# A change to a kernel

A Trainium2 kernel in Tile for eight cores. Each change is traced through the code before it is run; then its result is given, and at the end why.

## The inputs

From the reference program:

~~~python
D_MODEL = 1024
BATCH = 1
SEQ = 2048
DEPTH = 1
CHUNK = 64
EPS = 1e-6
HG_WIDTH = D_MODEL // 2
HG_DK = 128
HG_DV = 128
HG_HEADS = HG_WIDTH // HG_DK
RW_WIDTH = D_MODEL - HG_WIDTH
RW_HEAD = 64
RW_HEADS = RW_WIDTH // RW_HEAD
RW_DECAY_LORA = 64
RW_A_LORA = 64
RW_GATE_LORA = 128
RW_GN_EPS = 64e-5
HG_COLS = 4 * HG_WIDTH
RW_COLS = 3 * RW_WIDTH + RW_DECAY_LORA + RW_A_LORA + RW_GATE_LORA
IN_COLS = HG_COLS + RW_COLS
D_FF = ((8 * D_MODEL // 3 + 255) // 256) * 256
kernel_name = 'hymba_hgrn2_rwkv7_hybrid_block'
_drawn_inputs = setup_float32
def setup_float32(seed: int = 0) -> dict:
    key = jax.random.key(0)
    ks = jax.random.split(key, 24)
    f32 = jnp.float32
    nrm = lambda k, shape, s: jax.random.normal(k, shape, f32) * s
    return {
        'x': jax.random.normal(ks[0], (BATCH, SEQ, D_MODEL), f32),
        'norm1_w': 1.0 + nrm(ks[1], (DEPTH, D_MODEL), 0.05),
        'w_in': nrm(ks[2], (DEPTH, D_MODEL, IN_COLS), D_MODEL ** -0.5),
        'hg_lower_bounds': nrm(ks[3], (DEPTH + 1, HG_WIDTH), 0.1),
        'hg_norm_w': 1.0 + nrm(ks[4], (DEPTH, HG_WIDTH), 0.05),
        'rw_mix': jax.random.uniform(ks[5], (DEPTH, RW_COLS), f32),
        'rw_w0': jax.random.uniform(ks[6], (DEPTH, RW_WIDTH), f32, -5.0, -0.5),
        'rw_w2': nrm(ks[7], (DEPTH, RW_DECAY_LORA, RW_WIDTH), 0.1 * RW_DECAY_LORA ** -0.5),
        'rw_a0': nrm(ks[8], (DEPTH, RW_WIDTH), 0.5),
        'rw_a2': nrm(ks[9], (DEPTH, RW_A_LORA, RW_WIDTH), 0.5 * RW_A_LORA ** -0.5),
        'rw_g2': nrm(ks[10], (DEPTH, RW_GATE_LORA, RW_WIDTH), RW_GATE_LORA ** -0.5),
        'rw_k_k': 0.85 + nrm(ks[11], (DEPTH, RW_WIDTH), 0.05),
        'rw_k_a': 1.0 + nrm(ks[12], (DEPTH, RW_WIDTH), 0.05),
        'rw_r_k': nrm(ks[13], (DEPTH, RW_HEADS, RW_HEAD), 0.1),
        'rw_ln_w': 1.0 + nrm(ks[14], (DEPTH, RW_WIDTH), 0.05),
        'rw_ln_b': nrm(ks[15], (DEPTH, RW_WIDTH), 0.02),
        'w_out': nrm(ks[16], (DEPTH, D_MODEL, D_MODEL), D_MODEL ** -0.5),
        'norm2_w': 1.0 + nrm(ks[17], (DEPTH, D_MODEL), 0.05),
        'ffn_w1': nrm(ks[18], (DEPTH, D_MODEL, D_FF), D_MODEL ** -0.5),
        'ffn_w3': nrm(ks[19], (DEPTH, D_MODEL, D_FF), D_MODEL ** -0.5),
        'ffn_w2': nrm(ks[20], (DEPTH, D_FF, D_MODEL), D_FF ** -0.5),
        'final_norm_w': 1.0 + nrm(ks[21], (D_MODEL,), 0.05),
    }
def setup_float32(seed=0):
    import zlib
    import numpy as np
    out = dict(_drawn_inputs(seed))
    spreads = {}
    factors = {'hg_lower_bounds': 8.0,
     'hg_norm_w': 2.844,
     'rw_w2': 8.0,
     'rw_k_k': 3.921,
     'rw_k_a': 2.761,
     'rw_ln_w': 3.086,
     'rw_ln_b': 7.759,
     'norm2_w': 2.686}
    for name, (base, spread) in spreads.items():
        noise = np.random.default_rng([zlib.crc32(name.encode()), seed]).standard_normal(out[name].shape)
        drawn = base * np.exp(spread * noise) if base else spread * noise
        out[name] = __import__('jax').numpy.asarray(drawn.astype(out[name].dtype))
    for name, factor in factors.items():
        out[name] = (out[name] * factor).astype(out[name].dtype)
    return out
def setup_inputs():
    return {k: jnp.asarray(v).astype(jnp.bfloat16) for k, v in setup_float32(0).items()}
~~~

## The kernel

This version passes the check below. Parts that the changes do not touch are left out, as marked.

~~~python
import itertools
import math
import ml_dtypes
import numpy as np
import concourse.bass as bass
from concourse import mybir
from concourse.libnrt import PhysicalAddress, get_dma_mask_from_physical, logical_to_physical_core_id
AF = mybir.ActivationFunctionType
OP = mybir.AluOpType
BF = mybir.dt.bfloat16
F32 = mybir.dt.float32
P = 128
GROUPS = [list(range(8))]
C0 = math.exp(-0.5)
EPS = 1e-6
GN_EPS = 64e-5
def input_shard_spec():
    return {}
def _consts():
    i = np.arange(P)
    eye = np.eye(P)
    blk = (i[:, None] // 64 == i[None, :] // 64).astype(np.float64)
    cols = [eye, blk, eye - blk / 64, blk / 64, np.full((P, P), 1 / 128.0)]
    s, t = (i % 64)[:, None], np.arange(64)[None, :]
    cols += [-(t > s).astype(np.float64), (t >= s).astype(np.float64)]
    cols.append((s == t).astype(np.float64))
    for b in (1, 2, 4, 8, 16, 32):
        cols.append((((t // b) % 2 == 1) & (s // b == t // b - 1)).astype(np.float64))
    return np.concatenate(cols, axis=1).astype(ml_dtypes.bfloat16)
def _select():
    sel = np.zeros((8, 16, 2))
    for c in range(8):
        if c > 0:
            sel[c, c - 1, 0] = 1
        sel[c, 7 + c, 1] = 1
    return sel.astype(ml_dtypes.bfloat16)
def kernel(tc, ins, outs):
    nc = tc.nc
    V, A, G, T = nc.vector, nc.scalar, nc.gpsimd, nc.tensor
# ... lines 40 to 43 left out
    NCON = _consts().shape[1]
    const = tc.alloc_tile_pool(name="const", bufs=1)
    wst = tc.alloc_tile_pool(name="wst", bufs=4)
    main = tc.alloc_tile_pool(name="main", bufs=1)
    segp = tc.alloc_tile_pool(name="segp", bufs=2)
    tmp = tc.alloc_tile_pool(name="tmp", bufs=2)
    psa = tc.alloc_tile_pool(name="psa", bufs=3, space=bass.MemoryType.PSUM)
    psb = tc.alloc_tile_pool(name="psb", bufs=2, space=bass.MemoryType.PSUM)
    def behind(a, b):
        tc.add_manual_dep(a.ins, b.ins.name, mybir.DependencyInfo(mybir.DependencyClass.NoSync, mybir.DependencyReason.DATA), reason="order")
    phase = dict(pre=None, insts=[], ln=False, hg=True)
    def act(out_, in_, func, **kw):
        i = A.activation(out_, in_, func, **kw)
        if func not in (AF.Square, AF.Identity):
            if phase["pre"] is not None:
                behind(i, phase["pre"])
            phase["insts"].append(i)
        return i
    def table(name):
        p = A.preload_act_table_set(name)
        if phase["pre"] is not None:
            behind(p, phase["pre"])
        for i in phase["insts"]:
            behind(p, i)
        phase.update(pre=p, insts=[], ln="log" in name)
    def pa(s, shape, dt=F32, name="pa"):
        return psa.tile(shape, dt, tag=f"a{s}", name=name)
    def pb(shape, dt=F32, name="pb"):
        return psb.tile(shape, dt, tag="b", name=name)
    x = ins["x"][0]
    xs = [main.tile([P, 1024], BF, name=f"x{s}") for s in range(2)]
    xh = tmp.tile([16, 1024], BF, tag="k2", bufs=3, name="xh")
    con = const.tile([P, NCON], BF, name="con")
    sel = const.tile([16, 2], BF, name="sel")
    table("exp_and_others")
    nc.sync.dma_start(out=xs[0][:], in_=x[bass.ds(pid * 128, 128), :])
    nc.scalar.dma_start(out=xs[1][:], in_=x[bass.ds(pid * 128 + 1024, 128), :])
# ... lines 81 to 89 left out
    def param_rows(tile, names, eng, off=0):
        for nm, r in names:
            ap = ins[nm]
            if nm == "rw_r_k":
                src = ap[0].rearrange("(j q) k -> j (q k)", q=2)
            elif nm == "hg_lower_bounds":
                src = ap.rearrange("l (r p) -> (l r) p", p=P)
            else:
                src = ap[0].rearrange("(r p) -> r p", p=P)
            eng.dma_start(out=tile[off:off + r, :], in_=src)
            off += r
    prow1 = const.tile([30, P], BF, name="prow1")
    prow2 = const.tile([40, P], BF, name="prow2")
# ... lines 103 to 105 left out
    def load_win(c0, n, parts=1):
        t = wst.tile([P, 8, 512], BF, tag="w", name="wchunk")
        m = n // parts
        for i in range(parts):
            nc.sync.dma_start(out=t[:, :, i * m:(i + 1) * m], in_=w_in[:, :, c0 + i * m:c0 + (i + 1) * m])
        return t
    HGC = 2048
# ... lines 113 to 116 left out
    w2p = const.tile([P, 512], BF, name="w2p")
    a2p = const.tile([P, 512], BF, name="a2p")
    g2s = const.tile([P, 512], BF, name="g2s")
    nc.scalar.dma_start(out=w2p[0:64, :], in_=ins["rw_w2"][0])
    nc.scalar.dma_start(out=a2p[64:128, :], in_=ins["rw_a2"][0])
    nc.scalar.dma_start(out=g2s[:], in_=ins["rw_g2"][0])
    nhalf = const.tile([P, 1], F32, name="nhalf")
    G.memset(nhalf[:], -0.5)
    c_eps = const.tile([P, 1], F32, name="c_eps")
    G.memset(c_eps[:], EPS)
    c_gn = const.tile([P, 1], F32, name="c_gn")
    G.memset(c_gn[:], GN_EPS)
    c_ln = const.tile([P, 1], F32, name="c_ln")
    G.memset(c_ln[:], 10.0 * math.log(2.0))
    c_lh = const.tile([P, 1], F32, name="c_lh")
    G.memset(c_lh[:], math.log(0.5))
    prm = const.tile([P, 70], F32, name="prm")
# ... lines 134 to 137 left out
    nw2, kkw, kaw, rkw = prm[:, 30:38], prm[:, 38:42], prm[:, 42:46], prm[:, 46:50]
    lnw, lnb, hgn = prm[:, 50:54], prm[:, 54:58], prm[:, 58:62]
    omix = const.tile([P, 14], F32, name="omix")
    V.tensor_scalar(omix[:], mix, -1.0, 1.0, OP.mult, OP.add)
    V.tensor_scalar(prm[:, 22:30], prm[:, 22:30], 0.5, None, OP.mult)
    def rstd_of(src, n, name, pool=None):
        junk = (pool or tmp).tile([P, 1024], BF, tag="k2", bufs=1 if pool else 3, name="junk")
        ss = (pool or tmp).tile([P, 1], F32, tag="ss", bufs=2, name="ss")
        act(junk[0:n, :], src, AF.Square, accum_out=ss[0:n, :])
        ms = (pool or tmp).tile([P, 1], F32, tag="ms", bufs=2, name="ms")
        V.tensor_scalar(ms[0:n, :], ss[0:n, :], 1.0 / 1024, EPS, OP.mult, OP.add)
        rs = (pool or tmp).tile([P, 1], F32, tag="rs", bufs=2, name=name)
        if phase["ln"]:
# ... lines 151 to 156 left out
    hT = main.tile([P, 8, 258], BF, name="hT")
    for s in range(2):
        rs = rstd_of(xs[s][:], P, "rs")
        xn = tmp.tile([P, 1024], BF, tag="k2", bufs=3, name="xn")
        V.tensor_scalar(xn[:], xs[s][:], rs[:], None, OP.mult)
        pt = pb([P, 8, 128], BF)
        for k in range(8):
# ... lines 164 to 166 left out
    xhn = tmp.tile([16, 1024], BF, tag="k2", bufs=3, name="xhn")
    V.tensor_scalar(xhn[:], xh[:], rs[0:16, :], None, OP.mult)
    ph = pb([P, 8, 2])
    for k in range(8):
# ... lines 171 to 174 left out
    rs64 = const.tile([P, 1024], BF, name="rs64")
    G.memset(rs64[:], 1.0)
    G.memset(rs64[:].rearrange("p (a t) -> p a t", t=64)[:, :, 0:1], 0.0)
    last_mm, turn = [None], [0]
    def proj(w, c0, one_tag=False):
        turn[0] += 1
        ps = pa(0, [P, 258]) if one_tag and phase["hg"] else pb([P, 258]) if one_tag or turn[0] % 2 else pa(1, [P, 258])
        for k in range(8):
            last_mm[0] = T.matmul(ps[:], lhsT=w[:, k, c0:c0 + P], rhs=hT[:, k, :], start=k == 0, stop=k == 7)
        v = ps[:].rearrange("p (s t) -> p s t", s=2)
        return v[:, :, 1:129], v[:, :, 0:128]
    def shifted(w, c0, ct, dst, one_tag=False):
        cur, prev = proj(w, c0, one_tag)
        t1 = tmp.tile([P, 2, 128], F32, tag="f1", bufs=3, name="t1")
        act(t1[:], cur, AF.Identity, scale=omix[:, ct:ct + 1])
        V.scalar_tensor_tensor(dst, prev, mix[:, ct:ct + 1], t1[:], OP.mult, OP.add)
    big = lambda name, dt=BF: main.tile([P, 2, 4, 128], dt, name=name)
    b1 = lambda name, shape=(P, 2, 512), dt=BF: tmp.tile(list(shape), dt, tag="b2" if dt == BF else "f2", bufs=5 if dt == BF else 3, name=name)
# ... lines 193 to 195 left out
    vhg = main.tile([P, 2, 512], BF, name="vhg")
    sgm, aT, gT = big("sgm", F32), big("aT"), big("gT")
    kT, rT, vT = big("kT"), big("rT"), big("vT")
    lin = main.tile([P, 2, 128], BF, name="lin")
    l12 = tmp.tile([P, 2, 128], F32, tag="f1", bufs=3, name="l12")
# ... lines 201 to 203 left out
    dg = main.tile([P, 2, 128], BF, name="dg")
    l13 = tmp.tile([P, 2, 128], F32, tag="f1", bufs=3, name="l13")
    shifted(w_lin, 128, 13, l13[:])
    td = tmp.tile([P, 2, 128], F32, tag="f1", bufs=3, name="td")
    act(td[:], l13[:], AF.Tanh, scale=0.5)
    G.tensor_scalar(dg[:], td[:], 0.5, 0.5, OP.mult, OP.add)
    for j in range(4):
        ps = pb([P, 2, 2, 128])
        T.matmul(ps[:, 0], lhsT=w2p[:, j * P:(j + 1) * P], rhs=lin[:], start=True, stop=True)
        T.matmul(ps[:, 1], lhsT=a2p[:, j * P:(j + 1) * P], rhs=lin[:], start=True, stop=True)
        for k, (dst, b) in enumerate(((sgm, w0h), (aT, a0h))):
            ts = tmp.tile([P, 2, 128], F32, tag="f1", bufs=3, name="ts")
            act(ts[:], ps[:, k], AF.Tanh, scale=0.5, bias=b[:, j:j + 1])
            G.tensor_scalar(dst[:, :, j, :], ts[:], 0.5, 0.5, OP.mult, OP.add)
    def late_params():
        pp = pa(0, [P, 40], BF)
        with tc.issue_after(last_mm[0].ins):
            T.transpose(pp[:], prow2[:], ident[0:40, 0:40])
        V.tensor_copy(prm[:, 30:70], pp[:])
        V.tensor_scalar(oka[:], kaw, -1.0, 1.0, OP.mult, OP.add)
        V.tensor_sub(lb[:], prm[:, 62:66], prm[:, 66:70])
        act(lb[:], lb[:], AF.Tanh, scale=0.5)
        V.tensor_scalar(holb[:], lb[:], -0.25, 0.25, OP.mult, OP.add)
        V.tensor_scalar(hlb[:], lb[:], 0.25, 0.75, OP.mult, OP.add)
        V.tensor_scalar(hgnh[:], hgn, 0.5, None, OP.mult)
    oka, lb, holb, hlb, hgnh = (const.tile([P, 4], F32, name=n) for n in ("oka", "lb", "holb", "hlb", "hgnh"))
    def hg_proj():
        w = load_win(512, 512)
        yield
        for h in range(4):
            cur, _ = proj(w, h * P, True)
            t = tmp.tile([P, 2, 128], F32, tag="f1", bufs=3, name="sg")
            act(t[:], cur, AF.Tanh, scale=0.5)
            V.tensor_scalar(sgf[:, :, h, :], t[:], holb[:, h:h + 1], hlb[:, h:h + 1], OP.mult, OP.add)
            G.tensor_scalar(kf[:, :, h, :], sgf[:, :, h, :], -1.0, 1.0, OP.mult, OP.add)
            yield
        w = load_win(0, 512)
        for h in range(4):
            cur, _ = proj(w, h * P, True)
            t = tmp.tile([P, 2, 128], BF, tag="s1", bufs=8, name="sil")
            act(t[:], cur, AF.Tanh, scale=0.5)
            V.scalar_tensor_tensor(qf[:, :, h, :], t[:], 1.0, cur, OP.add, OP.mult)
            yield
        w = load_win(1024, 512)
        for s in range(2):
            ps = pb([P, 512])
            for k in range(8):
                T.matmul(ps[:], lhsT=hT[:, k, 129 * s + 1:129 * s + 129], rhs=w[:, k, :], start=k == 0, stop=k == 7)
            A.copy(vhg[:, s, :], ps[:])
            yield
    def gate_proj(w):
        for j in range(4):
            ps = pa(1, [P, 2, 128])
            T.matmul(ps[:], lhsT=g2s[:, j * P:(j + 1) * P], rhs=dg[:], start=True, stop=True)
            A.copy(gT[:, :, j, :], ps[:])
        yield
        for h in range(4):
            ps = pa(1, [P, 258])
            for k in range(8):
                T.matmul(ps[:], lhsT=w[:, k, h * P:(h + 1) * P], rhs=hT[:, k, :], start=k == 0, stop=k == 7)
                if k in (1, 3, 5) and h > 1:
                    yield
            cur = ps[:].rearrange("p (s t) -> p s t", s=2)[:, :, 1:129]
            t = tmp.tile([P, 2, 128], BF, tag="s1", bufs=8, name="sil")
            act(t[:], cur, AF.Tanh, scale=0.5)
            yield
            V.tensor_scalar(t[:], t[:], 1.0, hgnh[:, h:h + 1], OP.add, OP.mult)
            V.tensor_tensor(gn[:, :, h, :], t[:], cur, OP.mult)
    st = lambda name, shape, dt=BF, n=1: segp.tile(list(shape), dt, tag=name, name=name, bufs=n)
    bdsc = main.tile([P, 2, 4, 128], BF, name="bdsc")
    G.memset(bdsc[:], 0.0)
    hsnd = main.tile([P, 8, 2, 66], BF, name="hsnd")
    G.memset(hsnd[:, :, :, 65:66], 0.0)
    late = {}
    rs64f = rs64[:]
    heads = [(j, q) for j in range(4) for q in range(2)]
    H = lambda n: slice(64 * n, 64 * n + 64)
    hg = {}
    rw = [dict(), dict()]
    def hg_local():
        table("natural_log_exp_and_others")
        lf = b1("lf", (P, 2, 4, 128), F32)
        act(flat(lf[:]), flat(sgf[:]), AF.Ln)
        hb = b1("hb", (P, 2, 4, 128), F32)
        V.tensor_tensor_scan(flat(hb[:]), rs64f, flat(lf[:]), 0.0, OP.mult, OP.add)
        yield
        hbc = cn(hb[:])
        hc = b1("hc", (P, 2, 4, 128), F32)
        G.tensor_tensor(cn(hc[:]), hbc, hbc[:, :, 32:33].to_broadcast([P, 16, 64]), OP.subtract)
        ex, ex2 = b1("ex"), b1("ex2")
        fl3 = lambda t: t[:].rearrange("p s t -> p (s t)")
        act(fl3(ex), flat(hc[:]), AF.Exp, bias=c_lh[:])
        act(fl3(ex2), flat(hc[:]), AF.Exp, scale=-1.0)
        eref, elr, dec = (main.tile([P, 16], F32, name=n) for n in ("eref", "elr", "dec"))
        act(eref[:], hbc[:, :, 32], AF.Exp)
        act(elr[:], cn(hc[:])[:, :, 63], AF.Exp)
        act(dec[:], hbc[:, :, 63], AF.Exp)
        yield
        qe = main.tile([P, 2, 4, 128], BF, name="qe", tag="kT")
        ke = b1("ke", (P, 2, 4, 128))
        V.tensor_tensor(flat(ke[:]), fl3(ex2), flat(kf[:]), OP.mult)
        V.tensor_tensor(flat(qe[:]), fl3(ex), flat(qf[:]), OP.mult)
        keu = b1("keu", (P, 2, 4, 128))
        G.tensor_tensor(cn(keu[:]), cn(ke[:]), elr[:].unsqueeze(2).to_broadcast([P, 16, 64]), OP.mult)
        d4 = dec[:].rearrange("p (s h n) -> p s h n", s=2, h=4)
        for s in range(2):
# ... lines 310 to 313 left out
        for s in range(2):
# ... lines 315 to 323 left out
            ket = tmp.tile([P, 4, 128], BF, tag="s1", bufs=8, name="ket")
            A.copy(ket[:], pst[:])
            yield
            u0 = main.tile([P, 4, 128], BF, name=f"u0_{s}")
            for n in range(2):
# ... lines 329 to 331 left out
                if n == 0:
                    A.copy(u0[:], ps[:])
                else:
                    for h in range(4):
                        V.scalar_tensor_tensor(hsnd[:, 2 * h:2 * h + 2, s, 0:64], u0[:, h, :].rearrange("p (v c) -> p v c", v=2),
                                               dec[:, s * 8 + h * 2 + 1:s * 8 + h * 2 + 2], ps[:, h].rearrange("p (v c) -> p v c", v=2), OP.mult, OP.add)
                yield
            u0s.append(u0)
        eh = main.tile([P, 16], BF, name="eh")
        e2v = lambda t: t[:].rearrange("p (m n) -> p m n", n=2)
# ... lines 342 to 345 left out
        yield
        hg.update(eh=eh, qe=qe, u0=u0s)
    def a2a(dst, src):
        with tc.collective(replica_groups=GROUPS, shared_outs=[dst], sems=1) as cc:
            (sem,) = cc.sems
            inc = cc.remote_dma_broadcast_einops(dst, src, remote_sem=sem, rearrange="R P S F -> S P R F")
            cc.wait_inc(sem, inc, acquire=[dst])
    def hg_exchange():
        hrcv = late["hrcv"] = main.tile([P, 8, 2, 66], BF, name="hrcv", tag="aT")
        a2a(hrcv[:].rearrange("p c s f -> p c (s f)"), hsnd[:].rearrange("p c s f -> p c (s f)"))
    def hg_chain():
        HST = late["HST"] = main.tile([P, 8, 2, 64], BF, name="HST", tag="kf")
        hrcv = late["hrcv"]
        V.memset(HST[:, 0, 0, :], 0.0)
        for k in range(15):
            c, s, c1, s1 = k % 8, k // 8, (k + 1) % 8, (k + 1) // 8
            V.scalar_tensor_tensor(HST[:, c1, s1, :], HST[:, c, s, :], hrcv[:, c, s, 64:65], hrcv[:, c, s, 0:64], OP.mult, OP.add)
            if k % 2 == 0:
                yield
    def hg_return():
        HST, hin = late["HST"], main.tile([P, 8, 2, 64], BF, name="hin", tag="qf")
        late["hin"] = hin
        a2a(hin[:].rearrange("p c s f -> p c (s f)"), HST[:].rearrange("p c s f -> p c (s f)"))
    kraw, kp = big("kraw"), big("kp")
    ew = {}
    def rw_decay():
        cw = b1("cw", (P, 2, 4, 128), F32)
        V.tensor_tensor_scan(flat(cw[:]), rs64f, flat(sgm[:]), 0.0, OP.mult, OP.add)
        cwc = b1("cwc", (P, 2, 4, 128), F32)
        cwv = cn(cw[:])
# ... lines 376 to 379 left out
        e1, e2, e3 = (main.tile([P, 2, 4, 128], BF, name=n) for n in ("e1", "e2", "e3"))
        emid, wc = (main.tile([P, 16], BF, name=n) for n in ("emid", "wc"))
# ... lines 382 to 386 left out
        dgw = main.tile([P, 2, 4, 128], BF, name="dgw")
# ... lines 388 to 390 left out
    def rw_keys():
        for j in range(4):
            V.tensor_scalar(kraw[:, :, j, :], kT[:, :, j, :], kkw[:, j:j + 1], None, OP.mult)
        sq = b1("sq", (P, 2, 4, 128))
        sqi = act(flat(sq[:]), flat(kraw[:]), AF.Square)
        nrm, inv, kkn, bb = b1("nrm", (P, 2, 512), F32), b1("inv"), b1("kkn"), b1("bb")
        for s in range(2):
            ps = pa(s, [P, 512])
            T.matmul(ps[:], lhsT=jones, rhs=sq[:, s].rearrange("p j t -> p (j t)"), start=True, stop=True)
            V.tensor_scalar(nrm[:, s, :], ps[:], 1e-24, None, OP.max)
        yield
        table("natural_log_exp_and_others")
        behind(phase["pre"], sqi)
        for s in range(2):
            act(nrm[:, s, :], nrm[:, s, :], AF.Ln, scale=float(2 ** 20))
            act(inv[:, s, :], nrm[:, s, :], AF.Exp, scale=-0.5, bias=c_ln[:])
        table("exp_and_others")
        b16 = main.tile([P, 4, 2, 2, 512], BF, name="b16", tag="rcv")
        arr, btk, btu, aru = (b16[:, k] for k in range(4))
        sj = lambda t, s: t[:, s].rearrange("p j t -> p (j t)")
        e1l = cn(ew["e1"][:])[:, :, 63]
        for j in range(4):
            V.tensor_scalar(kp[:, :, j, :], aT[:, :, j, :], kaw[:, j:j + 1], oka[:, j:j + 1], OP.mult, OP.add)
        V.tensor_tensor(flat(kp[:]), flat(kp[:]), flat(kT[:]), OP.mult)
        yield
# ... lines 416 to 425 left out
    def rw_recep():
        arr, aru = ew["arr"], ew["aru"]
        for s in range(2):
            V.tensor_tensor(arr[:, s, 1, :], rT[:, s].rearrange("p j t -> p (j t)"), ew["e1"][:, s].rearrange("p j t -> p (j t)"), OP.mult)
            G.tensor_tensor(aru[:, s].rearrange("p a (m t) -> p a m t", t=64), arr[:, s].rearrange("p a (m t) -> p a m t", t=64),
                            ew["emid"][:, 8 * s:8 * s + 8].unsqueeze(1).unsqueeze(3).to_broadcast([P, 2, 8, 64]), OP.mult)
            yield
        brk = ew["brk"] = main.tile([P, 2, 4, 128], BF, name="brk", tag="kraw")
        V.tensor_tensor(flat(brk[:]), flat(rT[:]), flat(kp[:]), OP.mult)
        for j in range(4):
            V.tensor_scalar(brk[:, :, j, :], brk[:, :, j, :], rkw[:, j:j + 1], None, OP.mult)
        yield
    def tokmajor(s, src, dst, scale=None):
        ps = pa(s, [P, 4, 128], BF)
        for j in range(4):
            T.transpose(ps[:, j, :], src[:, j * P:(j + 1) * P], ident)
        pv = ps[:].rearrange("p j (q k) -> p (j q) k", q=2)
        if scale is None:
            A.copy(dst, pv)
        else:
            A.mul(dst, pv, scale)
    def rw_local(s):
        d = rw[s]
        arr, btk = ew["arr"][:, s], ew["btk"][:, s]
        AB, AK = st(f"AB{s}", (P, 8, 2, 64)), st(f"AK{s}", (P, 8, 2, 64))
        mbc = mask_ar.unsqueeze(1).to_broadcast([P, 4, 2, 64])
        def score(k, dst):
            for q in range(2):
                ps = pa(s, [P, 4, 2, 64])
                for j in range(4):
                    for n in range(2):
                        c = slice(j * P + 64 * n, j * P + 64 * n + 64)
                        T.matmul(ps[H(n), j], lhsT=btk[H(q), k, c], rhs=arr[H(q), :, c], start=True, stop=True)
                V.tensor_tensor(dst[:, q::2], ps[:], mbc, OP.mult)
# ... lines 460 to 464 left out
        for b in (1, 2, 4, 8, 16, 32):
            mb[b] = tmp.tile([P, 8, 64], BF, tag=f"mb{s}" if b > 1 else f"Y{s}", bufs=5 if b > 1 else 2, name="mb")
        V.tensor_tensor(mb[1][:], mt, bcl(levs[1]), OP.mult)
        Tt = tmp.tile([P, 8, 64], BF, tag=f"Tt{s}", bufs=2, name="Tt")
        V.tensor_tensor(Tt[:], mb[1][:], bcl(id64), OP.add)
        V.tensor_tensor(mb[2][:], mt, bcl(levs[2]), OP.mult)
        V.tensor_tensor(mb[4][:], mt, bcl(levs[4]), OP.mult)
        for b in (8, 16, 32):
            G.tensor_tensor(mb[b][:], mt, bcl(levs[b]), OP.mult)
        ps = pa(s, [P, 8, 64])
# ... lines 475 to 477 left out
        Tm = tmp.tile([P, 8, 64], BF, tag=f"Tm{s}", bufs=2, name="Tm")
        A.copy(Tm[:], ps[:])
        yield
        fl = lambda t: t[:].rearrange("p h t -> p (h t)")
        for b in (2, 4, 8, 16, 32):
# ... lines 483 to 486 left out
            Y = tmp.tile([P, 8, 64], BF, tag=f"Y{s}", bufs=2, name="Y")
            A.copy(Y[:], ps[:])
            if b == 4:
                score(1, AK)
# ... lines 491 to 497 left out
            Ttn = tmp.tile([P, 8, 64], BF, tag=f"Tt{s}", bufs=2, name="Tt")
            A.copy(Ttn[:], ps[:])
            if b < 32:
                ps = pa(s, [P, 8, 64])
# ... lines 502 to 504 left out
                Tmn = tmp.tile([P, 8, 64], BF, tag=f"Tm{s}", bufs=2, name="Tm")
                V.tensor_tensor(Tmn[:], ps[:], Tm[:], OP.add)
                Tm = Tmn
            Tt = Ttn
            yield
            if b == 2:
                vt, rtk = st(f"vt{s}", (P, 8, 64)), st(f"rtk{s}", (P, 8, 64))
                bht, kht = st(f"bht{s}", (P, 8, 64)), st(f"kht{s}", (P, 8, 64))
                x0 = segp.tile([P, 8, 128], BF, name="x0", tag=f"snd{s}", bufs=1)
                tokmajor(s, vT[:, s].rearrange("p j t -> p (j t)"), vt[:])
                tokmajor(s, ew["aru"][:, s, 0], x0[:, :, 0:64], -1.0)
            if b == 4:
                tokmajor(s, ew["btu"][:, s, 0], bht[:])
                ps = pa(s, [P, 8, 64])
                for h in range(8):
                    for n in range(2):
                        T.matmul(ps[H(n), h], lhsT=AK[H(n), h, 0, :], rhs=vt[H(n), h, :], start=True, stop=True)
                A.copy(x0[:, :, 64:128], ps[:])
            if b == 8:
                tokmajor(s, ew["btu"][:, s, 1], kht[:])
            if b == 16:
                tokmajor(s, ew["aru"][:, s, 1], rtk[:])
        pq = st(f"pq{s}", (P, 8, 128))
        for hh in (0, 4):
            ps = pa(s, [P, 4, 128])
            for h in range(4):
                for n in range(2):
                    T.matmul(ps[H(n), h], lhsT=Tt[H(n), hh + h, :], rhs=x0[H(n), hh + h, :], start=True, stop=True)
            (A.copy if hh == 0 else V.tensor_copy)(pq[:, hh:hh + 4, :], ps[:])
        yield
        snd = segp.tile([P, 8, 192], BF, name="snd", tag=f"snd{s}", bufs=1)
        V.memset(snd[0:64, :, 128:192], 0.0)
        ps = pa(s, [P, 8, 64])
        dv = ew["dgw"][:, s].rearrange("p j (n t) -> p j n t", n=2)
        for q in range(2):
            for n in range(2):
                T.matmul(ps[H(n), q::2, :], lhsT=ident[:, H(q)], rhs=dv[:, :, n, :], start=True, stop=False)
            for j in range(4):
                for n in range(2):
                    h = 2 * j + q
                    T.matmul(ps[H(n), h], lhsT=pq[H(n), h, 0:64], rhs=bht[H(n), h, :], start=False, stop=j == 3)
        A.copy(snd[:, :, 0:64], ps[:])
        ps = pa(s, [P, 8, 64])
        for h in range(8):
            for n in range(2):
                T.matmul(ps[H(1 - n), h], lhsT=bht[H(n), h, :], rhs=pq[H(n), h, 64:128], start=True, stop=False)
                T.matmul(ps[H(1 - n), h], lhsT=kht[H(n), h, :], rhs=vt[H(n), h, :], start=False, stop=True)
        V.tensor_copy(snd[:, :, 64:128], ps[:])
        ps = pa(s, [P, 8, 64])
        for q in range(2):
            T.matmul(ps[64:128, q::2, :], lhsT=ident[:, H(q)], rhs=dv[:, :, 0, :], start=True, stop=False)
            for j in range(4):
                h = 2 * j + q
                T.matmul(ps[64:128, h], lhsT=bht[0:64, h, :], rhs=pq[0:64, h, 0:64], start=False, stop=j == 3)
        A.copy(snd[64:128, :, 128:192], ps[64:128])
        d["snd"] = snd
        yield
        ps = pa(s, [P, 8, 64])
        for h in range(8):
            for n in range(2):
                T.matmul(ps[H(n), h], lhsT=pq[H(n), h, 0:64], rhs=AB[H(n), h, 1, :], start=True, stop=False)
                T.matmul(ps[H(n), h], lhsT=rtk[H(n), h, :], rhs=ident[H(n), H(n)], start=False, stop=True)
        rh = segp.tile([P, 8, 64], BF, name="rh", tag=f"bht{s}", bufs=1)
        A.copy(rh[:], ps[:])
        ps = pa(s, [P, 512])
        T.matmul(ps[:], lhsT=jones, rhs=ew["brk"][:, s].rearrange("p j t -> p (j t)"), start=True, stop=True)
        bv = st(f"bv{s}", (P, 4, 128))
        V.tensor_tensor(bv[:], ps[:].rearrange("p (a t) -> p a t", a=4), vT[:, s], OP.mult)
        d.update(rh=rh, bv=bv, pq=pq, AB=AB, AK=AK, vt=vt)
        yield
    ST = [main.tile([P, 9, 64], BF, name=f"ST{s}") for s in range(2)]
    def rw_exchange(s):
        rcv = st(f"rcv{s}", (P, 8, 192))
        a2a(rcv[:], rw[s]["snd"][:])
        rw[s]["rcv"] = rcv
    def rw_chain(s):
        rcv = rw[s]["rcv"]
        lo, hi = slice(0, 64), slice(64, 128)
        if s == 0:
            V.memset(ST[0][lo, 0, :], 0.0)
        pm, pn = pa(s, [P, 8, 64]), pa(s, [P, 8, 64])
        for c in range(8):
            T.matmul(pn[lo, c], lhsT=rcv[hi, c, 0:64], rhs=rcv[hi, c, 64:128], start=True, stop=True)
        for c in range(8):
            T.matmul(pm[lo, c], lhsT=rcv[hi, c, 128:192], rhs=rcv[hi, c, 0:64], start=True, stop=True)
        B2 = tmp.tile([P, 8, 64], BF, tag="s1", bufs=8, name="B2")
        V.tensor_tensor(B2[lo], pn[lo], rcv[lo, :, 64:128], OP.add)
        M2 = tmp.tile([P, 8, 64], BF, tag="s1", bufs=8, name="M2")
        A.copy(M2[lo], pm[lo])
        yield "pairs"
        if s == 1:
            V.tensor_copy(ST[1][lo, 0, :], ST[0][lo, 8, :])
        ps = pb([P, 8, 64])
        for c in range(8 if s == 0 else 7):
            T.matmul(ps[lo, c], lhsT=M2[lo, c, :], rhs=ST[s][lo, c, :], start=True, stop=True)
            V.tensor_tensor(ST[s][lo, c + 1, :], ps[lo, c], B2[lo, c, :], OP.add)
            yield
        px = pa(s, [P, 8, 64])
        for c in range(8):
            T.matmul(px[hi, c], lhsT=rcv[lo, c, 0:64], rhs=ST[s][lo, c, :], start=True, stop=True)
        V.tensor_tensor(ST[s][hi, 0:8, :], px[hi], rcv[hi, :, 64:128], OP.add)
        yield
    def rw_return(s):
        hst = segp.tile([P, 8, 64], BF, name="hst", tag=f"rtk{s}", bufs=1)
        a2a(hst[:], ST[s][:, 0:8, :])
        rw[s]["hst"] = hst
    oTs = [main.tile([P, 8, 128], BF, name=f"oT{s}", tag=f"e{s + 2}") for s in range(2)]
    fl = lambda ap: ap.rearrange("p a t -> p (a t)")
    s1 = lambda name: tmp.tile([P, 4, 128], BF, tag="s1", bufs=8, name=name)
    def hg_finish(s):
        oT = oTs[s]
        eh = hg["eh"][:].rearrange("p (s h n) -> p s h n", s=2, h=4)[:, s]
        h4 = late["hin"][:, :, s, :].rearrange("p (h v) c -> p h v c", v=2)
        sts = [s1("s0"), s1("s1")]
        for n in range(2):
            G.tensor_tensor(sts[n][:].rearrange("p h (v c) -> p h v c", v=2), h4, eh[:, :, n:n + 1].unsqueeze(3).to_broadcast([P, 4, 2, 64]), OP.mult)
        yield
        a0_, a1_ = sts
        po = pa(s, [P, 4, 128])
        for h in range(4):
            T.matmul(po[:, h], lhsT=vhg[:, s, h * P:(h + 1) * P], rhs=bdsc[:, s, h, :], start=True, stop=False)
            T.matmul(po[:, h, 0:64], lhsT=a0_[:, h, :], rhs=hg["qe"][:, s, h, 0:64], start=False, stop=False)
            T.matmul(po[:, h, 64:128], lhsT=hg["u0"][s][:, h, :], rhs=hg["qe"][:, s, h, 64:128], start=False, stop=False)
            T.matmul(po[:, h, 64:128], lhsT=a1_[:, h, :], rhs=hg["qe"][:, s, h, 64:128], start=False, stop=True)
            if h < 3:
                yield
        sq = s1("osq")
        act(sq[:], po[:], AF.Square)
        os_ = s1("os")
        V.tensor_tensor(os_[:], po[:], gn[:, s], OP.mult)
        yield
        pm = pa(s, [P, 512])
        T.matmul(pm[:], lhsT=hones, rhs=fl(sq[:]), start=True, stop=True)
        l1 = b1("l1", (P, 512), F32)
        act(l1[:], pm[:], AF.Ln, bias=c_eps[:])
        yield
        r1 = s1("r1")
        act(fl(r1[:]), l1[:], AF.Exp, scale=-0.5)
        yield
        V.tensor_tensor(oT[:, 0:4, :], os_[:], r1[:], OP.mult)
        yield
    def rw_gates(s):
        bv = rw[s]["bv"]
        for j in range(4):
            V.scalar_tensor_tensor(bv[:, j, :], bv[:, j, :], lnb[:, j:j + 1], gT[:, s, j, :], OP.add, OP.mult)
            A.mul(gT[:, s, j, :], gT[:, s, j, :], lnw[:, j:j + 1])
            if j % 2:
                yield
    def rw_finish(s):
        d, oT = rw[s], oTs[s]
        y = s1("y")
        for n in range(2):
            py = pa(s, [P, 4, 64])
            for h, (j, q) in enumerate(heads):
                T.matmul(py[H(q), j], lhsT=d["pq"][H(n), h, 64:128], rhs=d["AB"][H(n), h, 1, :], start=True, stop=False)
                T.matmul(py[H(q), j], lhsT=d["vt"][H(n), h, :], rhs=d["AK"][H(n), h, 1, :], start=False, stop=False)
                T.matmul(py[H(q), j], lhsT=d["hst"][H(n), h, :], rhs=d["rh"][H(n), h, :], start=False, stop=True)
            (A.copy if n + s == 0 else V.tensor_copy)(y[:, :, H(n)], py[:])
            if n == 0:
                yield
        yield
        pc = pa(s, [P, 512])
        T.matmul(pc[:], lhsT=cent, rhs=fl(y[:]), start=True, stop=True)
        sq2 = s1("osq2")
        act(fl(sq2[:]), pc[:], AF.Square)
        yield
        pv = pa(s, [P, 512])
        T.matmul(pv[:], lhsT=j64, rhs=fl(sq2[:]), start=True, stop=True)
        yc = s1("yc")
        V.tensor_tensor(fl(yc[:]), pc[:], gT[:, s].rearrange("p a t -> p (a t)"), OP.mult)
        l2 = b1("l2", (P, 512), F32)
        act(l2[:], pv[:], AF.Ln, bias=c_gn[:])
        yield
        r2 = s1("r2")
        act(fl(r2[:]), l2[:], AF.Exp, scale=-0.5)
        yield
        V.tensor_tensor(yc[:], yc[:], r2[:], OP.mult)
        V.tensor_tensor(oT[:, 4:8, :], yc[:], d["bv"][:], OP.add)
        yield
    def out_proj(s):
        d, oT = rw[s], oTs[s]
        x1 = main.tile([P, 1024], F32, name=f"x1_{s}", tag=("sgm", "sgf")[s])
        d["x1"] = x1
        pso = [pb([P, 512]) if s == 0 else pa(0, [P, 512]) for n in range(2)]
        for kk in (0, 4):
            for n in range(2):
                if kk == 0:
                    T.matmul(pso[n][:], lhsT=ident, rhs=xs[s][:, n * 512:(n + 1) * 512], start=True, stop=False)
                for k in range(kk, kk + 4):
                    T.matmul(pso[n][:], lhsT=oT[:, k, :], rhs=wout[n][:, k, :], start=False, stop=k == 7)
                if kk == 0:
                    yield
        yield
        ss2 = [tmp.tile([P, 1], F32, tag=f"ssq{n}", bufs=2, name="ssq") for n in range(2)]
        junk = tmp.tile([P, 1024], BF, tag="k2", bufs=3, name="junk")
        for n in range(2):
            act(junk[:, n * 512:(n + 1) * 512], pso[n][:], AF.Square, accum_out=ss2[n][:])
        ms = tmp.tile([P, 1], F32, tag="ms", bufs=2, name="ms")
        V.tensor_tensor(ms[:], ss2[0][:], ss2[1][:], OP.add)
        yield
        rs = tmp.tile([P, 1], F32, tag="rs", bufs=2, name="rs2")
        act(rs[:], ms[:], AF.Ln, scale=1.0 / 1024, bias=c_eps[:])
        act(rs[:], rs[:], AF.Exp, scale=-0.5)
        yield
        xn = tmp.tile([P, 1024], BF, tag="k2", bufs=3, name="xn2")
        V.tensor_scalar(xn[:, 0:512], pso[0][:], rs[:], None, OP.mult)
        act(xn[:, 512:1024], pso[1][:], AF.Identity, scale=rs[:])
        yield
        for g in range(2):
            pt = pa(g, [P, 4, 128], BF)
            for k in range(4):
                T.transpose(pt[:, k, :], xn[:, (4 * g + k) * P:(4 * g + k + 1) * P], ident)
            V.tensor_tensor(h2[:, 4 * g:4 * g + 4, s * P:(s + 1) * P], pt[:], bc3(nw2[:, 4 * g:4 * g + 4], 128), OP.mult)
        yield
        for n in range(2):
            (A.copy if n == 0 else V.tensor_copy)(x1[:, n * 512:(n + 1) * 512], pso[n][:])
        yield
    w2v = ins["ffn_w2"][0].rearrange("(f p) n -> p f n", p=P)
    w1v = ins["ffn_w1"][0].rearrange("(k p) n -> p k n", p=P)
    w3v = ins["ffn_w3"][0].rearrange("(k p) n -> p k n", p=P)
    def gather_store(cc, s, ga, fo):
        phys = lambda lg, arm: logical_to_physical_core_id(lg, arm.node_id_4, trn_type="TRN2")
        sem = cc.sems[s]
        for arm in tc.SwitchCoreId([mybir.EngineType.Pool, mybir.EngineType.SP], n=128):
            r = arm.logical % 8
            root = phys(arm.logical - r, arm)
            to = PhysicalAddress.from_phys(root)
            masks = [get_dma_mask_from_physical(phys(arm.logical - r + k, arm), root) for k in range(8)]
            cc.remote_dma(ga[:, r, :], fo[:], remote_sem=sem, pid=to.pnc, routing_id=to.rid, dma_engine_mask=masks[r])
            if r == 0:
                cc.wait_inc(sem, sum(m.bit_count() for m in masks), acquire=[ga[:]])
                nc.sync.dma_start(out=out[0, s * 1024:(s + 1) * 1024, :].rearrange("(r p) f -> p r f", p=P), in_=ga[:])
    hid = main.tile([P, 22, 256], BF, name="hid", tag="rcv")
    up = {}
    def ffn_load(f0):
        m = min(4, 22 - f0) * P
        for nm, v in (("a", w1v), ("b", w3v)):
            t = up[f0, nm] = wst.tile([P, 8, 512], BF, tag="w", name="wup")
            nc.sync.dma_start(out=t[:, :, 0:m], in_=v[:, :, f0 * P:f0 * P + m])
    def ffn_first(s):
        ps = up["ps", s] = [pa(1, [P, 4, 128]) if s == 0 else pb([P, 4, 128]) for nm in range(2)]
        for f in range(4):
            for pt, nm in zip(ps, "ab"):
                for k in range(8):
                    T.matmul(pt[:, f], lhsT=up[0, nm][:, k, f * P:(f + 1) * P], rhs=h2[:, k, s * P:(s + 1) * P], start=k == 0, stop=k == 7)
            yield
    def ffn_first_gate(s, pool):
        p1, p3 = up["ps", s]
        sl = pool.tile([P, 4, 128], BF, tag="sl", bufs=2, name="sl")
        act(sl[:], p1[:], AF.Silu)
        V.tensor_tensor(hid[:, 0:4, s * P:(s + 1) * P], p3[:], sl[:], OP.mult)
    def ffn():
        tmp.release()
        segp.release()
        ff = tc.alloc_tile_pool(name="ff", bufs=1)
        fw = main.tile([P, 1024], BF, name="fw", tag="kp")
        ga = [ff.tile([P, 8, 1024], BF, name=f"ga{s}") for s in range(2)]
        w2s = [ff.tile([P, 4 if i < 5 else 2, 1024], BF, name=f"w2c{i}") for i in range(6)]
        ffn_load(4)
        for _ in ffn_first(1):
            pass
        for s in range(2):
            ffn_first_gate(s, ff)
        for f0 in range(4, 22, 4):
            nf = min(4, 22 - f0)
            if f0 + 4 < 22:
                ffn_load(f0 + 4)
            for g in range(0, nf, 2):
                p1, p3 = pa(0, [P, 2, 256]), pa(1, [P, 2, 256])
                for pt, wt in ((p1, up[f0, "a"]), (p3, up[f0, "b"])):
                    for f in range(2):
                        for k in range(8):
                            T.matmul(pt[:, f], lhsT=wt[:, k, (g + f) * P:(g + f + 1) * P], rhs=h2[:, k, :], start=k == 0, stop=k == 7)
                sl = ff.tile([P, 2, 256], BF, tag="sl", bufs=2, name="sl")
                act(sl[:], p1[:], AF.Silu)
                V.tensor_tensor(hid[:, f0 + g:f0 + g + 2, :], p3[:], sl[:], OP.mult)
        for f0 in range(0, 22, 4):
            nf = min(4, 22 - f0)
            nc.sync.dma_start(out=w2s[f0 // 4][:, 0:nf, :], in_=w2v[:, f0:f0 + nf, :])
        nc.sync.dma_start(out=fw[:], in_=ins["final_norm_w"][:].unsqueeze(0).to_broadcast([P, 1024]))
        with tc.collective(replica_groups=GROUPS, shared_outs=[g[:] for g in ga], sems=2) as cc:
            for s in range(2):
                x1, fo = rw[s]["x1"], ff.tile([P, 1024], BF, name="fo", tag=("fo", "k2")[s], bufs=1)
                xw = wst.tile([P, 1024], F32, name="xw", tag="w")
                ms = None
                for c in ((slice(0, 512), slice(512, 1024)), (slice(0, 512), slice(512, 768), slice(768, 1024)))[s]:
                    m = c.stop - c.start
                    pd = pa(s, [P, m], name="pd")
                    for f in range(22):
                        T.matmul(pd[:], lhsT=hid[:, f, s * P:(s + 1) * P], rhs=w2s[f // 4][:, f % 4, c], start=f == 0, stop=f == 21)
                    V.tensor_tensor(x1[:, c], x1[:, c], pd[:], OP.add)
                    junk = ff.tile([P, 512], BF, tag="junk", bufs=2, name="junk")
                    ss = ff.tile([P, 1], F32, tag="ssq", bufs=3, name="ssq")
                    act(junk[:, 0:m], x1[:, c], AF.Square, accum_out=ss[:])
                    V.tensor_tensor(xw[:, c], x1[:, c], fw[:, c], OP.mult)
                    nm = ff.tile([P, 1], F32, tag="ms", bufs=3, name="ms")
                    V.tensor_scalar(nm[:], ss[:], 1.0 / 1024, EPS if ms is None else ms[:], OP.mult, OP.add)
                    ms = nm
                rs = ff.tile([P, 1], F32, tag="rs", bufs=2, name="rs3")
                G.tensor_tensor(rs[:], ms[:], nhalf[:], OP.pow)
                V.tensor_scalar(fo[:, 0:576], xw[:, 0:576], rs[:], None, OP.mult)
                act(fo[:, 576:1024], xw[:, 576:1024], AF.Identity, scale=rs[:])
                gather_store(cc, s, ga[s], fo)
        ff.release()
    h2 = main.tile([P, 8, 256], BF, name="h2", tag="hT")
    def drain(*gens):
        gens = list(gens)
        while gens:
            for g in list(gens):
                if next(g, "end") == "end":
                    gens.remove(g)
    def step(g, n=1):
        for _ in range(n):
            if next(g, "end") == "end":
                return False
        return True
    side, hgp = rw_decay(), hg_proj()
    w_r = load_win(HGC, 512)
    step(hgp)
    for w, dst, ct in ((w_k, kT, 4), (w_r, rT, 0)):
        for j in range(4):
            shifted(w, j * P, ct + j, dst[:, :, j, :])
            if ct == 4 and j == 0:
                late_params()
            step(side)
            if ct == 4 and j or ct != 4:
                step(hgp)
        if ct == 4:
            side = itertools.chain(rw_keys(), side)
            w_v = load_win(HGC + 1024, 512)
    while step(side):
        pass
    side = rw_recep()
    step(side)
    phase["hg"] = False
    g0, g1, hgl = rw_local(0), rw_local(1), itertools.chain(hgp, hg_local())
    for j in range(4):
        step(g0)
        if j > 1:
            step(g1)
        shifted(w_v, j * P, 8 + j, vT[:, :, j, :], True)
        step(side)
    while step(g0):
        step(g1)
        step(hgl)
    while step(hgl):
        pass
    w_g = load_win(1536, 512)
    wov = ins["w_out"][0].rearrange("(k p) n -> p k n", p=P)
    wout = []
    for n in range(2):
        t = wst.tile([P, 8, 512], BF, tag="w", name="woutc")
        nc.sync.dma_start(out=t[:], in_=wov[:, :, n * 512:(n + 1) * 512])
        wout.append(t)
    ffn_load(0)
    rw_exchange(0)
    hg_exchange()
    with tc.manual_schedule(engines={mybir.EngineType.PE, mybir.EngineType.DVE, mybir.EngineType.Activation}):
        c0, hc = rw_chain(0), hg_chain()
        while step(g1):
            pass
        rw_exchange(1)
        gp = gate_proj(w_g)
        step(gp)
        step(c0)
        table("exp_and_others")
        step(gp, 2)
        while step(c0):
            step(hc)
            step(gp)
        while step(hc):
            pass
        hg_return()
        rw_return(0)
        while step(gp):
            pass
        f0, f1, h0, h1 = rw_finish(0), rw_finish(1), hg_finish(0), hg_finish(1)
        o0, o1, u0 = out_proj(0), out_proj(1), ffn_first(0)
        step(h0), step(h1)
        gate = itertools.chain(rw_gates(0), rw_gates(1))
        c1 = rw_chain(1)
        step(c1, 3)
        for _ in range(3):
            step(c1), step(h0), step(gate)
        step(c1), step(f0), step(gate)
        while step(c1):
            step(gate)
        rw_return(1)
        while step(gate):
            pass
        table("natural_log_exp_and_others")
        for g in (f0, h0, h1, h1, h1, h1, f0, h0, f0, h1, h0, f0, h0, f0, f1, f1, h1, f1, h1, o0, f1, o0, f1, o0, f1, o0, o1, o1, o0, o1, o0, o0, u0, o1, u0, o1, o1, u0, o1, u0):
            step(g)
        drain(f0, h0, h1, f1)
        drain(u0, o0, o1)
        table("silu_and_others")
    ffn()
    for p in (psb, psa, main, wst, const):
        p.release()
~~~

## The check

Each version is built for the chip and then run in the instruction-level simulator with its race detector on. The run must end, and the outputs must be finite and agree with the reference within bounds. A version can fail by a data race, a semaphore race, a deadlock, NaN or inf, wrong values, a read of memory that it has not written, or a refusal by the build. The simulator fills memory that was never written with NaN and refuses most reads of bytes that still belong to an earlier tile. Tile gives a tile its slot at its first write; tiles of one tag take their slots in the order in which the code first writes them, while other ready work may be reordered; a deadlock over slots is found when the kernel is built.

## Change 1, to the kernel above

~~~diff
--- before.py
+++ after.py
@@ -252,12 +252,14 @@
             A.copy(vhg[:, s, :], ps[:])
             yield
     def gate_proj(w):
-        for j in range(4):
-            ps = pa(1, [P, 2, 128])
-            T.matmul(ps[:], lhsT=g2s[:, j * P:(j + 1) * P], rhs=dg[:], start=True, stop=True)
-            A.copy(gT[:, :, j, :], ps[:])
-        yield
         for h in range(4):
+            if h == 2:
+                for j in range(4):
+                    ps = pa(1, [P, 2, 128])
+                    T.matmul(ps[:], lhsT=g2s[:, j * P:(j + 1) * P], rhs=dg[:], start=True, stop=True)
+                    A.copy(gT[:, :, j, :], ps[:])
+                    if j % 2:
+                        yield
             ps = pa(1, [P, 258])
             for k in range(8):
                 T.matmul(ps[:], lhsT=w[:, k, h * P:(h + 1) * P], rhs=hT[:, k, :], start=k == 0, stop=k == 7)
@@ -265,6 +267,9 @@
                     yield
             cur = ps[:].rearrange("p (s t) -> p s t", s=2)[:, :, 1:129]
             t = tmp.tile([P, 2, 128], BF, tag="s1", bufs=8, name="sil")
+            if h == 0:
+                yield
+                table("exp_and_others")
             act(t[:], cur, AF.Tanh, scale=0.5)
             yield
             V.tensor_scalar(t[:], t[:], 1.0, hgnh[:, h:h + 1], OP.add, OP.mult)
@@ -544,12 +549,14 @@
                     h = 2 * j + q
                     T.matmul(ps[H(n), h], lhsT=pq[H(n), h, 0:64], rhs=bht[H(n), h, :], start=False, stop=j == 3)
         A.copy(snd[:, :, 0:64], ps[:])
+        yield
         ps = pa(s, [P, 8, 64])
         for h in range(8):
             for n in range(2):
                 T.matmul(ps[H(1 - n), h], lhsT=bht[H(n), h, :], rhs=pq[H(n), h, 64:128], start=True, stop=False)
                 T.matmul(ps[H(1 - n), h], lhsT=kht[H(n), h, :], rhs=vt[H(n), h, :], start=False, stop=True)
         V.tensor_copy(snd[:, :, 64:128], ps[:])
+        yield
         ps = pa(s, [P, 8, 64])
         for q in range(2):
             T.matmul(ps[64:128, q::2, :], lhsT=ident[:, H(q)], rhs=dv[:, :, 0, :], start=True, stop=False)
@@ -566,6 +573,7 @@
                 T.matmul(ps[H(n), h], lhsT=rtk[H(n), h, :], rhs=ident[H(n), H(n)], start=False, stop=True)
         rh = segp.tile([P, 8, 64], BF, name="rh", tag=f"bht{s}", bufs=1)
         A.copy(rh[:], ps[:])
+        yield
         ps = pa(s, [P, 512])
         T.matmul(ps[:], lhsT=jones, rhs=ew["brk"][:, s].rearrange("p j t -> p (j t)"), start=True, stop=True)
         bv = st(f"bv{s}", (P, 4, 128))
@@ -646,7 +654,9 @@
     def rw_gates(s):
         bv = rw[s]["bv"]
         for j in range(4):
-            V.scalar_tensor_tensor(bv[:, j, :], bv[:, j, :], lnb[:, j:j + 1], gT[:, s, j, :], OP.add, OP.mult)
+            G.tensor_scalar(bv[:, j, :], bv[:, j, :], lnb[:, j:j + 1], None, OP.add)
+        G.tensor_tensor(bv[:], bv[:], gT[:, s], OP.mult)
+        for j in range(4):
             A.mul(gT[:, s, j, :], gT[:, s, j, :], lnw[:, j:j + 1])
             if j % 2:
                 yield
@@ -861,39 +871,44 @@
     hg_exchange()
     with tc.manual_schedule(engines={mybir.EngineType.PE, mybir.EngineType.DVE, mybir.EngineType.Activation}):
         c0, hc = rw_chain(0), hg_chain()
+        gp = gate_proj(w_g)
+        step(c0)
+        for _ in range(3):
+            step(g1)
+            step(c0)
+        rw_exchange(1)
+        for _ in range(2):
+            step(g1)
+            step(c0)
         while step(g1):
             pass
-        rw_exchange(1)
-        gp = gate_proj(w_g)
         step(gp)
         step(c0)
-        table("exp_and_others")
         step(gp, 2)
+        step(c0)
         while step(c0):
             step(hc)
-            step(gp)
+        rw_return(0)
+        c1 = rw_chain(1)
+        step(c1)
+        step(hc)
         while step(hc):
-            pass
+            step(c1)
         hg_return()
-        rw_return(0)
-        while step(gp):
-            pass
         f0, f1, h0, h1 = rw_finish(0), rw_finish(1), hg_finish(0), hg_finish(1)
         o0, o1, u0 = out_proj(0), out_proj(1), ffn_first(0)
         step(h0), step(h1)
-        gate = itertools.chain(rw_gates(0), rw_gates(1))
-        c1 = rw_chain(1)
-        step(c1, 3)
-        for _ in range(3):
-            step(c1), step(h0), step(gate)
-        step(c1), step(f0), step(gate)
+        while step(gp):
+            step(c1)
+        drain(rw_gates(0), rw_gates(1))
+        table("natural_log_exp_and_others")
+        for g in (f0, f0, h0, h0, h0):
+            step(c1)
+            step(g)
         while step(c1):
-            step(gate)
+            pass
         rw_return(1)
-        while step(gate):
-            pass
-        table("natural_log_exp_and_others")
-        for g in (f0, h0, h1, h1, h1, h1, f0, h0, f0, h1, h0, f0, h0, f0, f1, f1, h1, f1, h1, o0, f1, o0, f1, o0, f1, o0, o1, o1, o0, o1, o0, o0, u0, o1, u0, o1, o1, u0, o1, u0):
+        for g in (h0, f0, h1, h1, h1, h1, h0, f0, h1, h0, f0, h0, f0, f1, f1, h1, f1, h1, o0, f1, o0, f1, o0, f1, o0, o1, o1, o0, o1, o0, o0, u0, o1, u0, o1, o1, u0, o1, u0):
             step(g)
         drain(f0, h0, h1, f1)
         drain(u0, o0, o1)
~~~

### Trace

1. The diff in order.
 - gate_proj: the four `g2s` matmuls and `gT` copies move to the `h == 2` trip (tag a1), with yields at j=1 and j=3. At `h == 0` there is a yield and then `table("exp_and_others")` before the Tanh.
 - rw_local: three yields are added, two inside the snd part and one after rh.
 - rw_gates: the DVE fused op becomes four `G.tensor_scalar` adds and one `G.tensor_tensor` on `bv`.
 - Main schedule: c0 starts before g1 ends, rw_return(0) precedes hg_return, c1 starts earlier, the gates are drained together, and the natural-log table comes before f0 and h0.

2. Does g1 reach `d["snd"]` before rw_exchange(1)? Let rw_local have N yields; the left-out lines fall before the tail, so N cancels. g0 takes 4 steps and then N-4 true steps. g1 takes 2 + (N-4) = N-2. The last yields are now pq, first snd part, second snd part, after `d["snd"] = snd`, after rh, after bv. Yield N-2 is the one after `d["snd"] = snd`, so snd1 is written before the manual section starts. In the loop of three, g1 runs to the rh yield, then to the bv yield after `d.update`, then ends. Later `step(g1)` calls on the finished generator do nothing. Both `snd` and `bv` exist in time.

3. Do the new yields leave a PSUM tile or a tag open? Each stands after its `ps` has been copied out. `rh` takes tag bht after the last bht matmuls, and `snd` takes the x0 slot after the pq matmuls, as before. More steps of hgl now fit beside g0, but it is finished by the end of `while step(hgl)` in either case. The middle of hg_local is partly left out; the order inside it does not change.

4. The manual section by hand for PE, DVE and ACT. c0 has 1 + 8 + 1 = 10 yields. First step: pn and pm in a0, then B2 and M2. The loop of three gives c=0,1,2 and the loop of two gives c=3,4. `step(gp)` runs the h=0 matmuls and stops before the Tanh. Then c=5. `step(gp, 2)` runs table, Tanh and yield, then the DVE ops, the h=1 matmuls and Tanh. Then c=6; the while loop gives c=7 and px, each with one hc step, and ends. All of `ST[0]`, hi rows included, precedes rw_return(0).

5. Is HST complete before hg_return? hc yields at k=0,2,...,14, which is 8 times. Two steps are done, `step(hc)` makes 3, and `while step(hc)` makes 4 to 8 true, then the end. k=14 writes `HST[:, 7, 1]`, the last entry, so HST is whole. In that loop c1 takes 5 steps after its first, reaching c=0..4.

6. Does c1 finish before rw_return(1)? c1 has 1 + 7 + 1 = 9 yields and 6 are used. gp resumes after the h=1 Tanh and yields at j=1, j=3, then k=1,3,5 and the Tanh for h=2, then the same four for h=3: 10 true steps. Each steps c1, so c=5, c=6 and px run and c1 ends. The later `step(c1)` calls are empty. `ST[1]` lo 0..7 comes from the copy and c=0..6; hi 0..7 comes from px. rw_return(1) reads exactly `0:8`. The source `ST[0][lo, 8, :]` was written at c=7 of c0, earlier on DVE.

7. Could tag a1, three banks, lock? When c1 starts, the h=1 `ps` of gp is still live because `cur` is read later. pn and pm make three. B2 and M2 are emitted before the next a1 tile, so two come back. On resuming, gp emits its DVE read of h=1 before the j=0 matmul, and each j tile is freed by its own `A.copy`. At px only the h=2 tile of gp is open beside it. In a0, py and po, then pc, pm and pv never exceed three: py goes at its copy, po at os_, pm at l1. Tag b holds c0's `ps`, then c1's; both are free before o0 takes two. No holder waits on something later in its own queue.

8. Could tag s1, eight slots, lock? First writes run B2_0, M2_0, sil0, sil1, B2_1, M2_1, two for h0, two for h1, sil2, sil3, y. At the h1 pair the live ones are sil1, B2_1, M2_1 and four state tiles: seven. B2_0, M2_0 and sil0 have finished readers. sil1 is read by DVE before sil2 is written. B2_1 and M2_1 end at c=6, before y. Later osq and os replace the state tiles, whose last PE read precedes them. Every reuse is freed by earlier code.

9. Collectives: can swapping rw_return(0) and hg_return make cores wait in a circle? Every core runs the same order, and each `a2a` takes its own `cc.sems`. rcv0 needs snd0, produced before the section; rcv1 needs snd1, also before it. The reuse of rtk0 by hst follows g0, and that of rtk1 follows g1. `hin` takes `qf` after the qe multiply. The early PE wait on rcv0 holds back only rh and bv, and no exchange sends those. This closes without a cycle.

10. rw_gates on GpSimd. `bv` [P,4,128], `lnb[:, j:j+1]` and `gT[:, s]` [P,4,128] are all SBUF, and the Trainium skill bars GpSimd only from PSUM. The scalar is a float32 [P,1] from prm, written by late_params long before. Does the split change the value? (bv + lnb)·gT stays the same, with one more bf16 rounding, a relative 2^-9, small. `A.mul` on gT must come after the Pool multiply: it overwrites what that multiply reads, and Tile tracks that read-then-write. Consecutive Pool instructions are not a barrier between cores, as the Trainium skill's GPSIMD page warns, but the multiply reads the `bv` that the adds write, and Tile tracks that and makes the multiply wait.

11. Is any reader of gT too early? gT is filled in gp at h=2; `while step(gp)` ends before `drain(rw_gates(0), rw_gates(1))`. f0 reads gT only in yc, after the scaling. gn is complete at the end of gp; `os_` comes later, at the fifth step of h0.

12. Activation sets: the Tanh of h=0 follows `table("exp_and_others")`, with no `act` between that table and the last hg_local one. All Tanhs end before the natural-log table, and the Ln and Exp of h0 and f0 follow it. The first h0 and h1 steps hold only Pool work and read `late["hin"]`, set by hg_return just before.

13. Remaining list: h0 has 4 steps and the list gives 4 more, total 8; f0 has 2 and gets 4, total 6; h1 gets 7 after its first; f1 gets 6. Both oT halves are written before out_proj(s) reads them: o0 begins after the eighth h0 and sixth f0, and o1 after f1's last step.

14. Weighing: no fault has been found. The riskiest new access is rw_return(1) reading `ST[1][:, 0:8, :]` with c1 stepped inside gp's loop; the ten gp steps, backed by `while step(c1): pass`, close it. Next is the in-place Pool update of `bv`, closed by tracked order on legal SBUF operands. The residue is left-out lines and the extra rounding. The forecast is a pass.

Verdict before the run: it passes the check (chance of passing: 90 in 100).

### Result

The version passed the check.

## Why change 1 passed

A near version read memory that it had not written, or went out of bounds:

~~~text
concourse.bass_interp.WorkerFailure: Worker process crashed during simulation: 2 (exit code 1), 6 (exit code 1)
Worker 2 raised RuntimeError: Attempt to read data for sbuf tensor gT_246 (id: 49) accessed memory that's uninitialized
(The other workers' errors are in this exception's `raised`, and on stderr.)
~~~

From that version to this one:

~~~diff
--- before.py
+++ after.py
@@ -899,7 +899,7 @@
         o0, o1, u0 = out_proj(0), out_proj(1), ffn_first(0)
         step(h0), step(h1)
-        drain(rw_gates(0), rw_gates(1))
         while step(gp):
             step(c1)
+        drain(rw_gates(0), rw_gates(1))
         table("natural_log_exp_and_others")
         for g in (f0, f0, h0, h0, h0):
~~~

The easiest place to break is `gT`. The change moves its only fill, `A.copy(gT[:, :, j, :], ps[:])`, from the start of `gate_proj` to the `h == 2` trip. Before that, one `step(gp)` had traced the fill. Now `step(gp)` and `step(gp, 2)` reach only yields 1 to 3, ending after the Tanh of h=1, so no line has yet written `gT`. The remaining ten yields, two of them in the fill, run in `while step(gp): step(c1)`. `drain(rw_gates(0), rw_gates(1))` stands after that loop, so `G.tensor_tensor(bv[:], bv[:], gT[:, s], OP.mult)` and `A.mul` follow all four copies in program order, and Tile turns that order into waits.

The near version put the drain before the loop, with the same generators. The multiply was then traced before any writer of `gT`, and Tile's tracking gives a read no dependency on a write that comes later in the code. Its message names exactly `gT_246` as uninitialized, in worker 2; worker 6 also crashed. The message does not name the reading instruction; likely it is the Pool multiply, since `A.mul` overwrites `gT` and so follows it. The rule comes from code and message: a read sees only writers that the code issues earlier.

The trace in hindsight. The forecast was right. Step 11 decided it: `while step(gp)` ends before the drain, and the near version's `gT_246` shows that this order is needed. The counts hold on recount: ten remaining `gp` yields, three remaining `c1` yields, eight `hc` yields, and g1 at yield N-2 before the section.

Step 9 is false in "holds back only rh and bv": in the fixed PE order the `gate_proj` matmuls and c1's matmuls also stand behind that wait, and `rw_return(1)` sends what c1 makes. There is still no circle, because `rcv0` needs only `snd0`, made before the section.

Step 3's "Each stands after its `ps` has been copied out" holds for the new yields of `rw_local` but not for `gate_proj`'s new yield at h=0, where `ps` is still open for the Tanh and the DVE multiply. That does no harm, because only c=5 of c0 runs in that gap and it takes no a1 tile.

Step 10's "a relative 2^-9" is half the bound: bf16 keeps eight significant bits, so one rounding can be off by a relative 2^-8. The check still passed with it.

Step 12 leans on left-out lines of `hg_local`. Its doubts, the slot tags and the extra bf16 rounding are settled for the simulator; a chip was not run.

To carry over. When a generator's writes are moved behind later yields, count the steps taken before each consumer is called, and check that the filling trip has been traced before the first read of that buffer.
